# A change to a kernel

A Trainium2 kernel in raw Bass. Each change is traced through the code before it is run; then its result is given, and at the end why.

## The inputs

From the reference program:

~~~python
D_MODEL = 1024
BATCH = 1
SEQ = 2048
DEPTH = 1
D_MIX = D_MODEL
POOL_WINDOWS = (2, 4, 8, 16)
N_POOL_GROUPS = len(POOL_WINDOWS)
POOL_WIDTH = D_MIX // 4
POOL_GROUP = POOL_WIDTH // N_POOL_GROUPS
DIFF_WIDTH = D_MIX // 2
DIFF_HEAD_DIM = 64
DIFF_HEADS = DIFF_WIDTH // (2 * DIFF_HEAD_DIM)
SB_WIDTH = D_MIX - POOL_WIDTH - DIFF_WIDTH
SB_HEAD_DIM = 64
SB_HEADS = SB_WIDTH // SB_HEAD_DIM
D_IN = POOL_WIDTH + 3 * DIFF_WIDTH + 3 * SB_WIDTH
D_FF = -(-(8 * D_MODEL) // (3 * 256)) * 256
Q_BLOCK = 128
EPS = 1e-6
_first_inputs = first_inputs
_narrow_inputs = first_inputs
CHUNK = 128
MIX_WIDTH = D_MODEL
GMLP_WIDTH = MIX_WIDTH // 2
GMLP_GROUP_DIM = 128
N_GMLP_GROUPS = GMLP_WIDTH // GMLP_GROUP_DIM
RET_WIDTH = MIX_WIDTH - GMLP_WIDTH
RET_HEAD_DIM = 128
N_RET_HEADS = RET_WIDTH // RET_HEAD_DIM
ROPE_THETA = 10000.0
PROJ_SIZES = [GMLP_WIDTH, GMLP_WIDTH, GMLP_WIDTH, RET_WIDTH, RET_WIDTH, RET_WIDTH, RET_WIDTH]
PROJ_WIDTH = sum(PROJ_SIZES)
def setup_inputs(seed=0):
    out = dict(first_inputs(seed))
    for name, value in second_inputs(seed + 1).items():
        if name != "x":
            out[name + "_2"] = value
    return out
def setup_inputs(seed=0):
    import zlib
    import numpy as np
    out = dict(_drawn_inputs(seed))
    spreads = {}
    factors = {'lam_q1': 8.0, 'g_pre_2': 2.8, 'ret_gn_g_2': 2.67}
    for name, (base, spread) in spreads.items():
        noise = np.random.default_rng([zlib.crc32(name.encode()), seed]).standard_normal(out[name].shape)
        drawn = base * np.exp(spread * noise) if base else spread * noise
        out[name] = __import__('jax').numpy.asarray(drawn.astype(out[name].dtype))
    for name, factor in factors.items():
        out[name] = (out[name] * factor).astype(out[name].dtype)
    return out
~~~

## The kernel

This version passes the check below. Parts that the changes do not touch are left out, as marked.

~~~python
import itertools
import math
from collections import deque
from contextlib import ExitStack
import numpy as np
import concourse.bass as bass
from concourse import mybir
F32 = mybir.dt.float32
FR = mybir.dt.float32r
I32 = mybir.dt.int32
BF = mybir.dt.bfloat16
ACT = mybir.ActivationFunctionType
ALU = mybir.AluOpType
AX = mybir.AxisListType.X
S = 2048
D = 1024
CT = 512
NC = S // CT
# ... lines 19 to 55 left out
    for _ in range(3):
# ... lines 57 to 65 left out
    def inc(self, name, event, by=1):
        if name not in self.sems:
            self.sems[name] = self.ctx.enter_context(self.nc.semaphore(name))
        self.count[name] = self.count.get(name, 0) + by
        self.at[event] = (name, self.count[name])
        return self.sems[name], by
    def landed(self, name, event):
        return self.inc(name, event, 16)
# ... lines 74 to 80 left out
        self.engine, self.sig, self.seen = engine, sig, {}
    def wait_ge(self, *event):
        if isinstance(self.engine, Counting):
            return
        name, value = self.sig.at[event]
        if self.seen.get(name, 0) < value:
            self.engine.wait_ge(self.sig.sems[name], value)
            self.seen[name] = value
class Ring:
    def __init__(self, n, held=()):
        self.held = [()] * n
        self.n = 0
        for i, h in enumerate(held):
            self.held[i] = tuple(h)
    def take(self, *freed):
        i = self.n % len(self.held)
        self.n += 1
        before, self.held[i] = self.held[i], freed
        return i, before
    def skip(self, n):
        self.n += n
    def all_held(self):
        return tuple(e for h in self.held for e in h)
# ... lines 104 to 130 left out
KEPT = 2 * NC * len(blocks_in())
SPLIT = KEPT + 2 * len(blocks_chunk())
# ... lines 133 to 144 left out
def order_of_work():
    steps = []
    do = steps.append
# ... lines 148 to 153 left out
    def rstd(stream, key, n, c0, width, after, src="ss"):
# ... lines 155 to 157 left out
    def projections():
        bank = Ring(4)
# ... lines 160 to 173 left out
        def flush(held=0, kps=range(4)):
# ... lines 175 to 221 left out
        def norm_scale(nm, c, g, engines, after=()):
# ... lines 223 to 232 left out
        def f_block(w, rd, first, done, joint=False, ready=False):
# ... lines 234 to 267 left out
        def t_block(ws, rd, dones, ahead=None, parts=(range(8),), ready=False):
            for g in range(2):
                if g and late:
                    flush(0, (3,) if ready else range(4))
                for w, done in zip(ws, dones):
                    u = unit()
                    b, before = bank.take(done("frees", g, u, None))
                    for v in range(2):
# ... lines 276 to 284 left out
                        last = ahead and g and w == ws[-1]
# ... lines 286 to 349 left out
        for _ in range(2):
# ... lines 351 to 356 left out
        ada = itertools.chain(ada_steps(), gw_steps())
# ... lines 358 to 370 left out
        for c in range(NC):
            rd = ("n1", c)
            late.append(lambda held, kps, c=c, rd=rd, free=big_free[1]: turn_round(rd, 1, scaled("n1", c, 1), "n1", free, None, held, kps))
            for nblk, (kind, c0, idx) in enumerate(blocks_in()):
                w = next_weights((c, nblk) != (0, 0))
                if (c, nblk) == (0, 0):
                    first_norm(1)
                    split_half()
# ... lines 379 to 385 stand in the diff
                    for cost in t_block([w], rd, [done], turn_next(c) if nblk == 9 else None):
                        if nblk >= 1 and (c, nblk) >= (0, 4):
                            next(ada, None)
                        yield cost
                    us = mm["n"] - 2, mm["n"] - 1
                else:
                    def done(what, f, u, b):
                        nonlocal us_all
                        if what == "frees":
                            return ("uc", u) if kind == "u" else ("ql", u)
# ... lines 396 to 453 left out
        for c in range(NC):
# ... lines 455 to 534 left out
            for kind, g in ffn_order():
                if kind == "g":
                    w = next_weights()
                    held = []
# ... lines 539 to 627 left out
            def ret_turn(h, buf):
                def turned():
                    nonlocal ret_after
                    _, before = turns.take(("rq", c, h))
                    _, before2 = keys.take(("rk", c, h))
                    do(("ret_turn", c, h, buf, before + before2, ret_after or small_first))
                    ret_after = (("ro", c, h),)
                return turned
            def ret_steps(h, bufs, toks):
                def scores():
                    _, before = turns.take(("rm", c, h))
                    _, before2 = keys.take(("rst", c, h, 3))
                    do(("ret_scores", c, h, bufs, before + before2, toks[1]))
                def out():
                    _, before = turns.take(("rc", c, h))
                    _, before2 = keys.take(("rc", c, h))
                    do(("ret_out", c, h, bufs, before + before2))
                def gate():
# ... lines 646 to 665 left out
            for nun, (kind, idx, req) in enumerate(units):
                bufs, last, own = [], [], deque()
                count, total = 0, 8 * len(req)
                ends = nun == len(units) - 1
                def taken(i):
# ... lines 671 to 677 left out
                    gate = kind == "g" and i == 2
# ... lines 679 to 743 left out
            def out_taken(i):
                def done(what, tile, u, b):
# ... lines 746 to 751 left out
                    if i and tile % 2:
                        rstd("proj", ("out", c, g), 2, 2 * g, 1024, [("sq", "out", c, s) for s in (2 * g, 2 * g + 1)])
                        for s in (2 * g, 2 * g + 1):
# ... lines 755 to 757 left out
                            if c < NC - 1:
                                stored_out.append(("load_x", "y", c + 1, s, (("fz", c, s),)))
                            after(8 if c < NC - 1 else 0, *stored_out)
# ... lines 761 to 763 left out
            ahead = (lambda kps: turn_round(("y", c + 1), 0, (("y", c + 1, 0),), "y", big_free[0], None, 2, kps)) if c < NC - 1 else None
            yield from t_wide(wide_weights(), rd, out_taken(1), ahead)
            rows_free = (("fy", c, 3),)
            pace[0] = 1.0
            gb_free = tuple(("out", c, t) for t in range(4)) + (("sq", "out", c, 3),)
# ... lines 769 to 775 stand in the diff
        tiles = [(c, j, qt) for c, j in heads for qt in range(4)]
        blocks_kv = [(c, j, kb) for c, j in heads for kb in (range(c + 1) if j < 4 else range(c, -1, -1))]
        loaded = {"k": 0, "v": 0, "q": 0}
        released = {"k": [], "v": [], "q": []}
        kslot, vslot, qslot = {}, {}, {}
        order = {"k": (kslot, blocks_kv, 4), "v": (vslot, blocks_kv, 4), "q": (qslot, tiles, 3)}
# ... lines 782 to 813 left out
        def in_halves(n, fn, first=False):
# ... lines 815 to 823 left out
        def scores(c, x, r):
            b, before = sring.take(("ex", x["x"], r) if x["j"] < 4 else ("sz", x["x"], r))
            do(("scores", c, x["x"], r, x["j"], x["qt"], x["kb"], x["w"], kslot[c, x["j"], x["kb"]],
                qslot[c, x["j"], x["qt"]], b, before))
            if r:
                if x["qt"] == 3:
                    released["k"].append(("sc", x["x"], r))
                if x["last"]:
                    released["q"].append(("sc", x["x"], r))
                load_ahead()
# ... lines 834 to 843 stand in the diff
                    load_ahead()
                if x["last"]:
# ... lines 846 to 852 stand in the diff
            j, qt = x["j"], x["qt"]
            do(("fold_out", c, x["x"], r, j, qt, fold_after[qt % 2]))
            fold_after[qt % 2] = (("ot", c, j, qt),)
            def turn_back():
                _, before = tring.take(("o2", c, j, qt))
                do(("turn_out", c, j, qt, before))
                do(("take_turned", c, j, qt, ob_after[j % 2]))
                if qt == 3:
# ... lines 861 to 870 stand in the diff
        m_after = {m: () for m in range(4)}
        for c in range(NC):
            yield "proj", c
# ... lines 874 to 877 left out
            def soft_exp(x, r):
# ... lines 879 to 892 left out
            for j in range(4):
                for qt in range(4):
                    tile = []
                    for kb in range(nc):
                        x = dict(j=j, qt=qt, g=4 * j + qt, kb=kb, w=CT if kb < c else 128 * qt + 128, first=kb == 0,
                                 last=kb == c, x=xid, p=[], b=[])
                        xid += 1
                        m = x["g"] % 4
                        for r in range(2):
# ... lines 902 to 904 left out
                            if r == 0:
                                tile.append(x)
                                if x["last"]:
# ... lines 908 to 910 left out
                                in_halves(2 * lag + 2, lambda x=x: weigh(c, x, 0, 128), True)
                            yield from half(softmax_cost(c, x["w"]) / 2)
            while any(soon):
# ... lines 914 to 919 stand in the diff
            def sb_scan(x, carry):
                x["c"], cbefore = cslot.take(("sz", x["x"], x["r"]))
                do(("sb_scan", x["x"], x["r"], x["w"], x["b"], x["a"], x["c"], cbefore, x["first"],
                    None if x["first"] else (carry["x"], carry["c"])))
            behind = {}
            for j in (4, 5):
                for qt in range(4):
                    for kb in range(nc)[::-1]:
                        for r in range(2):
                            x = dict(j=j, qt=qt, kb=kb, w=CT if kb < c else 128 * qt + 128, first=kb == c, last=kb == 0, x=xid, r=r)
                            x["b"] = scores(c, x, r)
                            sb_logs(x)
                            in_halves(1, lambda x=x, carry=behind.get(r): sb_scan(x, carry))
                            in_halves(3, lambda x=x: do(("sb_weights", x["x"], x["r"], x["w"], x["a"])))
# ... lines 934 to 936 left out
                            for _ in range(2):
                                yield from half(sticks_cost(c, x["w"]) / 2)
                        xid += 1
# ... lines 940 to 945 stand in the diff
    pace = [1.0]
    wants = [None]
    rate = sum(attention_cost(c) for c in range(NC)) / 1940.0
# ... lines 949 to 974 left out
        if start is None and kv_first and 0 in proj_done:
# ... lines 976 to 978 left out
    for _, late_steps in chores:
        steps.extend(late_steps)
    return steps
def build(nc, I, const, out, scr):
    with ExitStack() as ctx:
        def sbt(name, n, dt=F32, stack=ctx):
            return stack.enter_context(nc.sbuf_tensor(name, [128, n], dt))
# ... lines 986 to 989 left out
        with ExitStack() as lay:
            W5 = sbt("W5", 2048, FR, lay)
        RAW = sbt("RAW", 3072)
        CB = sbt("CB", 640)
        ST = sbt("ST", 512)
        GROW = sbt("GROW", 256)
        ROW = sbt("ROW", 1024)
        SM = sbt("SM", 592)
        with ExitStack() as lay:
            KV = sbt("KV", 8192, FR, lay)
# ... lines 1000 to 1005 stand in the diff
            STG = sbt("STG", 4096, FR, lay)
        with ExitStack() as lay:
            AT = sbt("AT", 4096, FR, lay)
        GB = sbt("GB", 4608)
        PS = [ctx.enter_context(nc.psum_tensor(f"PS{i}", [128, 512], F32)) for i in range(8)]
# ... lines 1011 to 1050 left out
        ACC = KVF[:, 4096:7168]
        ADA = [KVF[:, 7168:8192], KVF[:, 2048:3072]]
        ONEM = KVF[:, 3072:3200]
        NU = CT + 16
        pua = [XH[:, NU * f:NU * f + NU] for f in range(2)]
# ... lines 1056 to 1062 stand in the diff
        def ev(i):
            return GB[:, 2048 + 256 * i:2048 + 256 * i + 256]
        gwraw, gwmade = GB[:, 4352:4480], GB[:, 4480:4608]
# ... lines 1066 to 1088 left out
        def stage(s):
            return STG[:, 1024 * s:1024 * s + 512], STG[:, 1024 * s + 512:1024 * s + 1024]
        def keys_of(kb):
            return KV[:, 2048 * kb:2048 * kb + 1024]
        def values_of(kb):
            return KV[:, 2048 * kb + 1024:2048 * kb + 2048]
        def queries(s):
# ... lines 1096 to 1101 stand in the diff
            return PP[:, 3072 + 256 * (qt % 2):3328 + 256 * (qt % 2)]
        def gated(s):
            return XS[:, 512 * s:512 * s + 512]
# ... lines 1105 to 1108 left out
        def outs_of(j):
            return OB[:, 512 * (j % 2):512 * (j % 2) + 512]
# ... lines 1111 to 1124 left out
        inc, landed = sig.inc, sig.landed
        def tensor_program(pe):
# ... lines 1127 to 1162 left out
            def gemm_w(u, w, t, j, b, before, rd):
# ... lines 1164 to 1166 left out
                qh, ql = half_of(2 * w + j)
# ... lines 1168 to 1189 left out
            def turn_x(rd, g, ks, b, before, made, kind, free, evs):
                for e in before + made:
                    on.wait_ge(*e)
                on.wait_ge("first")
# ... lines 1194 to 1212 left out
            def scores(c, x, r, j, qt, kb, w, ks, q, b, before):
                for e in before:
                    on.wait_ge(*e)
                on.wait_ge("k", c, j, kb)
# ... lines 1217 to 1222 left out
            def turn_p(x, r, w, p, made, bbefore):
                on.wait_ge(*made)
                for e in bbefore:
                    on.wait_ge(*e)
                src = probs(p)
# ... lines 1228 to 1250 stand in the diff
                on.wait_ge("th", x, r)
                on.wait_ge("tl", x, r)
                vv = values_of(vs).rearrange("p (t r m) -> p t r m", t=4, r=2)
                pp = turned_both(s)
                o = PS[7][:, 256 * r:256 * r + 256].rearrange("p (a q) -> p a q", a=2)
                for i in range(w // 128):
                    m = pe.matmul(o, vv[:, i, r, :], pp[:, :, 128 * i:128 * i + 128],
                                  start=first and i == 0 and r == 0, stop=last and i == w // 128 - 1, skip_group_check=True)
                m.then_inc(*inc("weighed", ("pv", x, r)))
            def turn_out(c, j, qt, before):
                on.wait_ge("of", c, j, qt)
# ... lines 1262 to 1266 left out
            def ada_cols(b, before):
                for e in before:
                    on.wait_ge(*e)
                for n in range(2):
                    on.wait_ge("ada", 7, n)
# ... lines 1272 to 1275 left out
            def ada_rows(bb):
                on.wait_ge("ada", 7, 2)
# ... lines 1278 to 1336 left out
        def scalar_program(act):
# ... lines 1338 to 1344 left out
            def split_w(n, slot_free):
# ... lines 1346 to 1348 left out
                act.activation(half_of(n)[0], rawp(n), ACT.Copy).then_inc(*inc("w_hi", ("w_hi", n)))
            def square(nm, c, t, src, to, col, after):
                for e in after:
                    on.wait_ge(*e)
                dst = junk if to == "junk" else xs[:, t, :]
# ... lines 1354 to 1381 left out
            def turn_x(rd, g, ks, b, before, made, kind, free, evs):
                for e in free:
                    on.wait_ge(*e)
                for i, k in enumerate(ks):
                    hi = bigh[:, k, 256 * g:256 * g + 256]
# ... lines 1387 to 1390 left out
                    else:
# ... lines 1392 to 1394 left out
                        else:
                            on.wait_ge("first")
# ... lines 1397 to 1400 left out
                            m = act.activation(hi, src, ACT.Identity, scale=scale_col(kind, k))
                    m.then_inc(*inc("x_hi", ("xh", rd, g, k)))
            def store_qk(c, u, kind, b, s, sbefore, ft):
                on.wait_ge("mm", u)
                for e in sbefore:
                    on.wait_ge(*e)
                act.activation(stage(s)[0], PS[b][:, :], ACT.Identity,
                               scale=0.125 if kind == "q" else 1.0).then_inc(*inc("qkv_hi", ("qh", u)))
            def store_v(c, u, b, s, sbefore, ft, g):
# ... lines 1410 to 1416 stand in the diff
            def put_qk(c, u, kind, s, ft):
                on.wait_ge("qh", u)
                on.wait_ge("ql", u)
                for a, src in enumerate(stage(s)):
                    for r in range(2):
                        rows = src[64 * r:64 * r + 64, :].bitcast(F32)
                        if kind == "q":
                            act.dma_start(QS[ft, 4 * c:4 * c + 4, :, a, r, :].rearrange("q d t -> d q t"),
                                          rows.rearrange("d (q t) -> d q t", q=4)).then_inc(*landed(f"s_st{s}", ("qst", u)))
                        else:
# ... lines 1427 to 1440 stand in the diff
            def soft_exp(x, r, m, kb, w, b, s, before, m_after):
                nm, sm, _ = norm_cols(m, 4 * r + kb, 1)
                on.wait_ge("mx", x, r)
# ... lines 1444 to 1446 left out
            def soft_factors(c, g, m, nk, x):
# ... lines 1448 to 1451 left out
                                   bias=SC2[:, 4 * m + r:4 * m + r + 1]).then_inc(*inc("p_factor", ("gf", c, g, r)))
            def split_p(x, r, w, s, sbefore):
                on.wait_ge("tp", x, r)
# ... lines 1455 to 1460 stand in the diff
                for e in before:
                    on.wait_ge(*e)
                act.activation(a, PS[4 + b][:, 0:w], ACT.Abs).then_inc(*inc("sb_log", ("sab", x, r)))
# ... lines 1464 to 1467 left out
            def sb_weights(x, r, w, a_):
# ... lines 1469 to 1471 left out
            def head_square(c, j, made, used):
                n = 4 if j < 4 else 8
                en = 512 // n
# ... lines 1475 to 1484 left out
            def gate(c, held, s, before):
# ... lines 1486 to 1491 left out
            def up(c, u, b, s, f, gu, a, at_free):
                on.wait_ge("up", u)
                for e in at_free:
                    on.wait_ge(*e)
                act.activation(at[a][:, 0, f, :], gated(s), ACT.Copy).then_inc(*inc("act_hi", ("ah", u)))
            def ada(g, n, na):
# ... lines 1498 to 1507 left out
            def take_p(u, b, buf, g, after):
# ... lines 1509 to 1511 left out
                act.activation(pbv(buf)[:, 2 * g:2 * g + 2, :], two(b), ACT.Copy).then_inc(*inc("p_taken", ("pc", u)))
# ... lines 1513 to 1524 left out
            def ret_turn(c, h, B, before, read):
# ... lines 1526 to 1528 left out
                act.activation(qT, PS[2][:, :], ACT.Copy).then_inc(*inc("ret_qk", ("rq", c, h)))
                act.activation(kT, PS[3][:, :], ACT.Copy).then_inc(*inc("ret_qk", ("rk", c, h)))
            def take_o(c, u, b, t, n0, after):
                on.wait_ge("mm", u)
                for e in after:
                    on.wait_ge(*e)
# ... lines 1535 to 1541 stand in the diff
                    mine[kind](*a)
        def vector_program(dve):
            on = Waits(dve, sig)
            def start():
                dve.memset(ONE, 1.0).then_inc(*inc("lam_step", ("one",)))
            def constants():
# ... lines 1548 to 1550 left out
                dve.reduce_sum(LAME[:, 0:1], LAMV[:, 0:64], AX).then_inc(*inc("lam_step", ("lam1",)))
# ... lines 1552 to 1555 left out
                dve.reduce_sum(LAME[:, 1:2], LAMV[:, 0:64], AX).then_inc(*inc("lam_step", ("lam2",)))
# ... lines 1557 to 1562 left out
            def rstd(key, n, c0, width, after, src, used):
# ... lines 1564 to 1567 left out
                dve.tensor_scalar(v, s, 1.0 / width, EPS, ALU.mult, ALU.add).then_inc(*inc("norm_step", ("var",) + key))
# ... lines 1569 to 1573 left out
                dve.tensor_scalar(t, t, -0.5, 1.5, ALU.mult, ALU.add).then_inc(*inc("norm_step", ("y3",) + key))
# ... lines 1575 to 1589 left out
            def rstd_pair(c, g, used):
# ... lines 1591 to 1596 left out
                dve.tensor_scalar(v1, s1, 1.0 / 1024, EPS, ALU.mult, ALU.add).then_inc(*inc("norm_step", ("v1",) + key))
                dve.tensor_scalar(tv, s2, 1.0 / 1024, None, ALU.mult).then_inc(*inc("norm_step", ("v2",) + key))
                on.wait_ge("v2", *key)
                dve.scalar_tensor_tensor(v2, v1, EPS, tv, ALU.mult, ALU.add).then_inc(*inc("norm_step", ("var",) + key))
# ... lines 1601 to 1605 left out
                dve.tensor_scalar(t_, t_, -0.5, 1.5, ALU.mult, ALU.add).then_inc(*inc("norm_step", ("y3",) + key))
# ... lines 1607 to 1616 left out
            def turn_x(rd, g, ks, b, before, made, kind, free, evs):
                los = [bigl[:, k, 256 * g:256 * g + 256] for k in ks]
                his = [bigh[:, k, 256 * g:256 * g + 256].bitcast(F32) for k in ks]
                if kind == "pre":
                    on.wait_ge("xp", rd, g, ks[-1])
                    on.wait_ge("mod")
                    for i, k in enumerate(ks):
                        for e in evs[i][1]:
                            on.wait_ge(*e)
                        dve.tensor_scalar(ev(evs[i][0]), PS[b][:, 256 * i:256 * i + 256], GPC[:, k:k + 1], SHC[:, k:k + 1], ALU.mult,
                                          ALU.add).then_inc(*inc("x_out", ("xe", rd, g, k)))
# ... lines 1628 to 1639 left out
            def store_u(c, u, b, s, sbefore, f):
                on.wait_ge("mm", u)
                for e in sbefore:
                    on.wait_ge(*e)
                dve.tensor_copy(stage(s)[0].bitcast(F32), PS[b][:, :]).then_inc(*inc("u_out", ("uc", u)))
            def store_qk(c, u, kind, b, s, sbefore, ft):
                hi, lo = stage(s)
                on.wait_ge("qh", u)
# ... lines 1648 to 1653 stand in the diff
            def pool_load(c, u_stored, free):
                for e in free:
                    on.wait_ge(*e)
                dve.memset(pw, 0.0).then_inc(*inc("pool_step", ("pwz", c)))
            def pool_sums(c, f):
# ... lines 1659 to 1664 left out
                    while w < hi_w:
                        dst, s0 = pbuf[(n + 1) % 2], 2 * w - 1
                        if n:
                            on.wait_ge("ps", c, f, n, 0)
                        dve.tensor_tensor(dst[:, s0:NU], src[:, s0:NU], src[:, s0 - w:NU - w],
                                          ALU.add).then_inc(*inc("pool_step", ("ps", c, f, n + 1, 0)))
# ... lines 1671 to 1673 left out
                        for part, at_w in enumerate((lo_w, hi_w)):
                            if w == at_w:
                                on.wait_ge("ps", c, f, n, 0)
                                rows = slice(64 * part, 64 * part + 64)
                                dve.tensor_copy(pl[rows, :], dst[rows, 16:NU]).then_inc(*inc("pool_step", ("pc", c, f, part)))
# ... lines 1679 to 1687 left out
            def pool_mix(c, f, b, before):
                on.wait_ge("pm", c, f)
                dve.tensor_copy(pua[f][:, 0:CT], PS[b][:, :]).then_inc(*inc("pool_out", ("po", c, f)))
            def soft_max(x, r, m, kb, w, b, last, m_after):
                on.wait_ge("sc", x, r)
                nm, _, _ = norm_cols(m, 4 * r + kb, 1)
# ... lines 1694 to 1699 left out
                dve.tensor_reduce(nm, PS[4 + b][:, 0:w], AX, ALU.max, negate=True).then_inc(*inc("row_max", ("mx", x, r)))
            def soft_factors(c, g, m, nk, x):
# ... lines 1702 to 1704 left out
                dve.tensor_reduce(sc[:, 0:2], nm, AX, ALU.min).then_inc(*inc("soft_step", ("gm", c, g)))
            def soft_finish(c, g, m, nk):
# ... lines 1707 to 1711 left out
                dve.reduce_sum(sc[:, 2:4], sm, AX).then_inc(*inc("soft_step", ("g2", c, g)))
# ... lines 1713 to 1718 left out
            def combine(x, c, g, m, kb, w, p):
                q = 8 * m + kb + 4
                on.wait_ge("pw", x)
                on.wait_ge("g5", c, g)
                dve.scalar_tensor_tensor(probs(p[0])[:, 0:w], probs(p[1])[:, 0:w], MX[:, q:q + 1], probs(p[0])[:, 0:w], ALU.mult,
                                         ALU.add).then_inc(*inc("combined", ("cmb", x)))
            def split_p(x, r, w, s, sbefore):
# ... lines 1726 to 1738 stand in the diff
                on.wait_ge("pv", x, r)
                for e in before:
                    on.wait_ge(*e)
                dve.tensor_reduce(dst, src.rearrange("p r a q -> p r q a"), AX, ALU.add).then_inc(*inc("o_step", ("of", c, j, qt)))
            def take_turned(c, j, qt, O_before):
                dst = outs_of(j)[:, 128 * qt:128 * qt + 128].rearrange("p (r e) -> p r e", r=2)
                src = PS[6][:, 0:256].rearrange("p (r a e) -> p r a e", r=2, a=2)
                on.wait_ge("ot", c, j, qt)
                for e in O_before:
                    on.wait_ge(*e)
                dve.tensor_reduce(dst, src.rearrange("p r a e -> p r e a"), AX, ALU.add).then_inc(*inc("o_step", ("o2", c, j, qt)))
            def sb_scan(x, r, w, b, a_, cs, cbefore, first, carry):
# ... lines 1751 to 1753 left out
                dve.scalar_tensor_tensor(a, z, 0.0, a, ALU.max, ALU.add).then_inc(*inc("sb_step", ("sp", x, r)))
# ... lines 1755 to 1767 left out
                dve.tensor_tensor_scan(o[:, ::-1], ONE.broadcast_to([128, w]), a[:, ::-1], init, ALU.mult,
                                       ALU.add).then_inc(*inc("sb_step", ("ss", x, r)))
# ... lines 1770 to 1776 left out
            def add_out(c, u, b, t, n0):
                on.wait_ge("mm", u)
                on.wait_ge("x", "y", c, t)
                dst = xh[:, t, n0:n0 + 512]
                dve.tensor_tensor(dst, PS[b][:, :], dst, ALU.add).then_inc(*inc("residual", ("res", u)))
            def up(c, u, b, s, f, gu, a, at_free):
                on.wait_ge("mm", u)
                on.wait_ge("sg", gu)
                dve.tensor_tensor(gated(s), PS[b][:, :], gated(s), ALU.mult).then_inc(*inc("upped", ("up", u)))
# ... lines 1786 to 1790 left out
            def ada(g, n, na):
# ... lines 1792 to 1794 left out
                if g == 0:
                    dve.tensor_scalar(acc, a, CC[:, 0:1], None, ALU.mult).then_inc(*inc("ada_step", ("ada", g, n)))
                else:
                    on.wait_ge("ada", g - 1, n)
                    dve.scalar_tensor_tensor(acc, a, CC[:, g:g + 1], acc, ALU.mult, ALU.add).then_inc(*inc("ada_step", ("ada", g, n)))
            def ada_cols(b, before):
# ... lines 1801 to 1803 left out
                dve.tensor_tensor(SHC, SHC, MODC[:, 0:8], ALU.add).then_inc(*inc("ada_step", ("shc",)))
                dve.tensor_tensor(SCC, SCC, MODC[:, 8:16], ALU.add).then_inc(*inc("ada_step", ("scc0",)))
# ... lines 1806 to 1965 left out
        def gpsimd_program(pool):
            on = Waits(pool, sig)
            def split_w(n, slot_free):
                on.wait_ge("w_hi", n)
                for i in range(2):
                    hi, lo = [a[:, 512 * i:512 * i + 512] for a in half_of(n)]
                    pool.tensor_tensor(lo, rawp(n)[:, 512 * i:512 * i + 512], hi.bitcast(F32),
                                       ALU.subtract).then_inc(*inc("w_lo", ("w_lo", n, i)))
            def turn_x(rd, g, ks, b, before, made, kind, free, evs):
# ... lines 1975 to 1977 left out
                hi, lo = bigh[:, k, 256 * g:256 * g + 256], bigl[:, k, 256 * g:256 * g + 256]
# ... lines 1979 to 1991 left out
            def up(c, u, b, s, f, gu, a, at_free):
                hi, lo = at[a][:, 0, f, :], at[a][:, 1, f, :]
# ... lines 1994 to 2004 left out
        def sync_program(sp):
# ... lines 2006 to 2008 left out
            def constants_first(i):
                if i:
                    sp.dma_start(G1C, col(I["norm1_g"][0, :]), allow_slow_non_contiguous=True).then_inc(*landed("s_first", ("first",)))
                else:
                    sp.dma_start(CB[:, :], const[:, 0:640]).then_inc(*landed("s_first", ("first",)))
# ... lines 2014 to 2025 left out
            def constants():
# ... lines 2027 to 2030 left out
                for f in range(2):
                    sp.dma_start(US[f, :, 0:16], GB[:, 4096:4112]).then_inc(*landed("s_us", ("zero", f)))
# ... lines 2033 to 2052 left out
            def keep_w(n):
                on.wait_ge("w_lo", n, 1)
                s = half_place(n)
                sp.dma_start(WS[n - KEPT, :, :], place_of(n).bitcast(F32)).then_inc(*landed(f"s_keep{s}", ("kept", n)))
            def fetch_w(n, after):
                for e in after:
                    on.wait_ge(*e)
                first = KEPT + (n - KEPT) % (SPLIT - KEPT)
                on.wait_ge("kept", first)
                s = half_place(n)
                sp.dma_start(place_of(n).bitcast(F32), WS[first - KEPT, :, :]).then_inc(
                    *landed(f"s_fetch{s}", ("fetched", n)))
            def pool_load(c, u_stored, free):
# ... lines 2066 to 2072 left out
                for f in range(2):
                    sp.dma_start(pua[f], US[f, :, CT * c:CT * c + NU]).then_inc(*landed("s_u", ("ul", c, f)))
                sig.at["pwl", c] = sig.at["ul", c, 1]
            def pool_store(c):
                for f in range(2):
                    on.wait_ge("po", c, f)
                    sp.dma_start(ys_v[:, 4 * c:4 * c + 4, 128 * f:128 * f + 128],
                                 pua[f][:, 0:CT].rearrange("p (t e) -> p t e", t=4)).then_inc(*landed("s_us", ("pst", c)))
            def load_k(c, j, kb, s, after):
                for e in after:
                    on.wait_ge(*e)
                sp.dma_start(keys_of(s).bitcast(F32), KS[j, kb, :, :, :].rearrange("p r t -> p (r t)")).then_inc(
                    *landed(f"s_k{s}", ("k", c, j, kb)))
# ... lines 2086 to 2093 stand in the diff
                for d in range(2):
                    sp.dma_start(queries(s)[64 * d:64 * d + 64, :].bitcast(F32),
                                 QS[j, 4 * c + qt, :, :, :, :].rearrange("d a r t -> d (a r t)")).then_inc(
                                     *landed(f"s_q{s}", ("q", c, j, qt)))
            def store_head(c, j):
                on.wait_ge("fm", c, j)
                sp.dma_start(ys_v[:, 4 * c:4 * c + 4, 256 + 128 * j:384 + 128 * j],
                             outs_of(j).rearrange("p (t e) -> p t e", t=4)).then_inc(*landed(f"s_o{j % 2}", ("yst", c, j)))
# ... lines 2102 to 2106 left out
            def load_ada(g, n, na):
                if na >= 2:
                    on.wait_ge("ada", (na - 2) // 3, (na - 2) % 3)
# ... lines 2110 to 2114 left out
            def ada_rows(bb):
                on.wait_ge("gp", 1)
                sp.dma_start(GP[0:1, :], ROW[0:1, :]).then_inc(*landed("s_gp", ("gps",)))
# ... lines 2118 to 2122 left out
            def load_tables(c, after):
# ... lines 2124 to 2130 left out
                sp.dma_start(GB[:, 4096:4608], GWS[:, :, :].rearrange("p g t -> p (g t)")).then_inc(*landed("s_r2", ("r2l", c)))
# ... lines 2132 to 2135 left out
            def store_tables():
                on.wait_ge("cs")
                for i, a in enumerate((cos_all, sin_all)):
                    sp.dma_start(TB[i, :, :], a).then_inc(*landed("s_tab", ("tables",)))
# ... lines 2140 to 2143 left out
            def make_gw(g, b, before):
                on.wait_ge("gwm", g)
                sp.dma_start(GWS[:, g, :], gwmade).then_inc(*landed("s_gws", ("gws", g)))
# ... lines 2147 to 2180 left out
        def _(e):
            tensor_program(e)
        @block.scalar
        def _(e):
            scalar_program(e)
        @block.vector
        def _(e):
            vector_program(e)
        @block.gpsimd
        def _(e):
            gpsimd_program(e)
        @block.sync
        def _(e):
# ... lines 2194 to 2197 left out
def kernel(**inputs):
# ... lines 2199 to 2202 left out
    for name in _INS:
        a = np.ascontiguousarray(inputs[name])
        arrays[f"in_{name}"] = a
        aps[name] = nc.dram_tensor(f"in_{name}", a.shape, mybir.dt.from_np(a.dtype), kind="ExternalInput").ap()
    arrays["shape_constants"] = shape_constants()
# ... lines 2208 to 2214 stand in the diff
    r = run_bass_kernel_spmd(nc, [arrays], core_ids=[0])
    return r.results[0]["out_0"]
~~~

## The check

Each version is built for the chip and then run in the instruction-level simulator with its race detector on. The run must end, and the outputs must be finite and agree with the reference within bounds. A version can fail by a data race, a semaphore race, a deadlock, NaN or inf, wrong values, a read of memory that it has not written, or a refusal by the build. The simulator fills memory that was never written with NaN and refuses most reads of bytes that still belong to an earlier tile.

## Change 1, to the kernel above

~~~diff
--- before.py
+++ after.py
@@ -379,7 +379,7 @@
                 if kind == "v":
                     def done(what, g, u, b):
                         if what == "frees":
-                            return ("ql", u)
+                            return ("ql" if idx == 2 else "qh", u)
                         s, before = staged.take(("qst", u))
                         do(("store_v", c, u, b, s, before, 2 * idx, g))
                         put_later(("put_v", c, u, s, 2 * idx, g))
@@ -769,7 +769,7 @@
     def attention():
         sring, tring, oring = Ring(2), Ring(1), Ring(1)
         pch = Ring(10, [(("tables",),)] * 10)
-        pt = Ring(2)
+        pt = Ring(4)
         ob_after = [(), ()]
         fold_after = [(), ()]
         heads = [(c, j) for c in range(NC) for j in range(6)]
@@ -834,10 +834,11 @@
             return b
         def weigh(c, x, r, en):
             o_before = ()
+            j, qt = x["j"], x["qt"]
             if x["first"] and r == 0:
-                _, o_before = oring.take(("o2" if en == 128 else "of", c, x["j"], x["qt"]))
-            do(("pv" if en == 128 else "pv_sb", c, x["x"], r, x["j"], x["qt"], x["kb"], x["w"], x["s"], vslot[c, x["j"], x["kb"]], en, x["first"],
-                x["last"], o_before))
+                _, o_before = oring.take(("o2" if en == 128 else "of", c, j, qt))
+            do(("pv" if en == 128 else "pv_sb", c, x["x"], r, j, qt, x["kb"], x["w"], x["s"], vslot[c, j, x["kb"]],
+                x["first"], x["last"], o_before))
             if r == 128 // en - 1:
                 if x["qt"] == 3:
                     released["v"].append(("pv", x["x"], r))
@@ -846,7 +847,7 @@
                     take = take_out if en == 128 else fold_out
                     (take(c, x, r, en) if c == 0 else in_halves(1, lambda: take(c, x, r, en), True))
         def take_out(c, x, r, en):
-            do(("take_out", c, x["x"], r, x["j"], x["qt"], en, ob_after[x["j"] % 2]))
+            do(("take_out", c, x["x"], r, x["j"], x["qt"], ob_after[x["j"] % 2]))
             if x["qt"] == 3:
                 in_halves(1, lambda: finish_head(c, x["j"]))
         def fold_out(c, x, r, en):
@@ -861,10 +862,10 @@
                     in_halves(1, lambda: finish_head(c, j))
             in_halves(FB, turn_back)
         def turn(x, r, src, made):
-            b, bbefore = tring.take(("tl", x["x"], r))
+            b, bbefore = tring.take(("tl", x["x"], r) if x["j"] > 3 else ("tw", x["x"]))
             x["s"], sbefore = pt.take(("pv", x["x"], r))
             do(("turn_p", x["x"], r, x["w"], src, made, bbefore))
-            do(("split_p", x["x"], r, x["w"], x["s"], sbefore))
+            do(("split_p" if x["j"] > 3 else "keep_p", x["x"], r, x["w"], x["s"], sbefore))
         yield "proj", 0
         load_ahead()
         yield 8.0
@@ -914,6 +915,7 @@
                 yield from half(0.8)
             aslot, cslot = Ring(6, pch.held[:6]), Ring(3, pch.held[7:])
             fold_after[0] = fold_after[1] = pch.held[6]
+            pt = Ring(2, [pt.held[2 * i] + pt.held[2 * i + 1] for i in range(2)])
             def sb_logs(x):
                 x["a"], before = aslot.take(("tp", x["x"], x["r"]))
                 do(("sb_logs", x["x"], x["r"], x["w"], x["b"], x["a"], before))
@@ -940,6 +942,7 @@
             while any(soon):
                 yield from half(0.8)
             pch = Ring(10, aslot.held + [fold_after[0] + fold_after[1]] + cslot.held)
+            pt = Ring(4, [pt.held[i // 2] for i in range(4)])
             att_done.add(c)
     proj, att = projections(), attention()
     spent = {"proj": 0.0, "att": 0.0, "paced": 0.0}
@@ -1000,6 +1003,8 @@
         KVF = sbt("KVF", 8192)
         QQ = sbt("QQ", 1536, FR)
         PP = sbt("PP", 5120)
+        with ExitStack() as lay:
+            PTW = sbt("PTW", 2048, F32, lay)
         PT = sbt("PT", 2048, FR)
         OB = sbt("OB", 1024)
         with ExitStack() as lay:
@@ -1056,7 +1061,7 @@
         pbuf = [XH[:, NU * (2 + f):NU * (3 + f)] for f in range(2)]
         pls = [XH[:, 4 * NU + CT * f:4 * NU + CT * f + CT] for f in range(2)]
         pw = XH[:, 4096 - 256:4096]
-        QS, KS, VS, US, YS, GP, GWS, WS, TB = [scr[n] for n in ("QS", "KS", "VS", "US", "YS", "GP", "GWS", "WS", "TB")]
+        QS, KS, VS, VW, US, YS, GP, GWS, WS, TB = [scr[n] for n in ("QS", "KS", "VS", "VW", "US", "YS", "GP", "GWS", "WS", "TB")]
         x_v = I["x"][0, :, :].rearrange("(t p) d -> p t d", p=128)
         o_v = out[0, :, :].rearrange("(t p) d -> p t d", p=128)
         ys_v = YS.rearrange("(t p) d -> p t d", p=128)
@@ -1096,6 +1101,10 @@
             return QQ[:, 512 * s:512 * s + 512]
         def turned(s):
             return PT[:, 1024 * s:1024 * s + 512], PT[:, 1024 * s + 512:1024 * s + 1024]
+        def whole(s):
+            return PTW[:, 512 * s:512 * s + 512]
+        def whole_values_of(kb):
+            return KVF[:, 2048 * kb + 1024:2048 * kb + 1536]
         def turned_both(s):
             return PT[:, 1024 * s:1024 * s + 1024].rearrange("p (a t) -> p a t", a=2)
         def folded(qt):
@@ -1228,23 +1237,17 @@
                 for i in range(w // 128):
                     m = pe.transpose(PS[6][:, 128 * i:128 * i + 128], src[:, 128 * i:128 * i + 128], ident)
                 m.then_inc(*inc("p_turned", ("tp", x, r)))
-            def pv(c, x, r, j, qt, kb, w, s, vs, en, first, last, o_before):
+            def pv(c, x, r, j, qt, kb, w, s, vs, first, last, o_before):
                 on.wait_ge("v", c, j, kb)
                 for e in o_before:
                     on.wait_ge(*e)
-                on.wait_ge("th", x, r)
-                on.wait_ge("tl", x, r)
-                vv = values_of(vs).rearrange("p (t a e) -> p t a e", t=4, a=2)
-                hi, lo = turned(s)
-                e0 = en * r
-                o = PS[7][:, 128 * r:128 * r + 2 * en]
+                on.wait_ge("tw", x)
+                vv = whole_values_of(vs).rearrange("p (t e) -> p t e", t=4)
                 for i in range(w // 128):
-                    pe.matmul(o, hi[:, 128 * i:128 * i + 128], vv[:, i, :, e0:e0 + en], start=first and i == 0 and r == 0,
-                              stop=False, skip_group_check=True)
-                    m = pe.matmul(o[:, 0:en], lo[:, 128 * i:128 * i + 128], vv[:, i, 0, e0:e0 + en], start=False,
+                    m = pe.matmul(PS[7][:, 0:128], whole(s)[:, 128 * i:128 * i + 128], vv[:, i, :], start=first and i == 0,
                                   stop=last and i == w // 128 - 1, skip_group_check=True)
                 m.then_inc(*inc("weighed", ("pv", x, r)))
-            def pv_sb(c, x, r, j, qt, kb, w, s, vs, en, first, last, o_before):
+            def pv_sb(c, x, r, j, qt, kb, w, s, vs, first, last, o_before):
                 on.wait_ge("v", c, j, kb)
                 for e in o_before:
                     on.wait_ge(*e)
@@ -1410,7 +1413,8 @@
                 on.wait_ge("mm", u)
                 for e in sbefore:
                     on.wait_ge(*e)
-                act.activation(stage(s)[0], PS[b][:, :], ACT.Copy).then_inc(*inc("qkv_hi", ("qh", u)))
+                to = stage(s)[0] if ft == 4 else stage(s)[0].bitcast(F32)
+                act.activation(to, PS[b][:, :], ACT.Copy).then_inc(*inc("qkv_hi", ("qh", u)))
             def put_u(c, u, s, f):
                 on.wait_ge("uc", u)
                 act.dma_start(US[f, :, 16 + CT * c:16 + CT * c + CT], stage(s)[0].bitcast(F32)).then_inc(*landed(f"s_st{s}", ("ust", u)))
@@ -1427,14 +1431,16 @@
                             act.dma_start(KS[ft, c, 64 * a:64 * a + 64, r, :], rows).then_inc(*landed(f"s_st{s}", ("qst", u)))
             def put_v(c, u, s, ft, g):
                 on.wait_ge("qh", u)
+                if ft < 4:
+                    for f in range(2):
+                        view = stage(s)[0].rearrange("p (u n) -> p u n", u=2)[:, :, 128 * f:128 * f + 128]
+                        act.dma_start(VW[ft + f, c, :, 2 * g:2 * g + 2, :], view.bitcast(F32)).then_inc(*landed(f"s_st{s}", ("qst", u)))
+                    return
                 on.wait_ge("ql", u)
                 for a, src in enumerate(stage(s)):
                     for f in range(2):
                         view = src.rearrange("p (u n) -> p u n", u=2)[:, :, 128 * f:128 * f + 128]
-                        if ft < 4:
-                            act.dma_start(VS[ft + f, c, :, 2 * g:2 * g + 2, a, :], view.bitcast(F32)).then_inc(*landed(f"s_st{s}", ("qst", u)))
-                            continue
-                        by_head = VS[ft + f, c, :, :, :, :].rearrange("p t a e -> p (t a e)").rearrange("p (t r a e) -> p t r a e", t=4, r=2, a=2)
+                        by_head = VS[f, c, :, :, :, :].rearrange("p t a e -> p (t a e)").rearrange("p (t r a e) -> p t r a e", t=4, r=2, a=2)
                         for i in range(2):
                             act.dma_start(by_head[:, 2 * g + i, :, a, :],
                                           view[:, i, :].rearrange("p (r e) -> p r e", r=2).bitcast(F32)).then_inc(*landed(f"s_st{s}", ("qst", u)))
@@ -1455,6 +1461,11 @@
                 for e in sbefore:
                     on.wait_ge(*e)
                 act.activation(turned(s)[0][:, 0:w], PS[6][:, 0:w], ACT.Copy).then_inc(*inc("p_hi", ("th", x, r)))
+            def keep_p(x, r, w, s, sbefore):
+                on.wait_ge("tp", x, r)
+                for e in sbefore:
+                    on.wait_ge(*e)
+                act.activation(whole(s)[:, 0:w], PS[6][:, 0:w], ACT.Copy).then_inc(*inc("p_hi", ("tw", x)))
             def sb_logs(x, r, w, b, a_, before):
                 a = probs(a_)[:, 0:w]
                 on.wait_ge("sc", x, r)
@@ -1535,7 +1546,7 @@
                 act.activation(og[:, t, n0:n0 + 512], PS[b][:, :], ACT.Copy).then_inc(*inc("o_taken", ("oc", u)))
             mine = dict(start=start, constants=constants, split_w=split_w, square=square, rstd=rstd, rstd_pair=rstd_pair, scale=scale,
                         turn_x=turn_x, store_qk=store_qk, store_v=store_v, put_u=put_u, put_qk=put_qk, put_v=put_v,
-                        soft_exp=soft_exp, soft_factors=soft_factors, split_p=split_p, sb_logs=sb_logs, sb_weights=sb_weights, head_square=head_square, gate=gate, up=up, ada=ada,
+                        soft_exp=soft_exp, soft_factors=soft_factors, split_p=split_p, keep_p=keep_p, sb_logs=sb_logs, sb_weights=sb_weights, head_square=head_square, gate=gate, up=up, ada=ada,
                         rotary_tables=rotary_tables, take_p=take_p, take_g=take_g, ret_gate=ret_gate, ret_turn=ret_turn, take_o=take_o)
             for kind, *a in steps:
                 if kind in mine:
@@ -1648,6 +1659,8 @@
                 dve.scalar_tensor_tensor(lo, PS[b][:, :], 0.125 if kind == "q" else 1.0, hi.bitcast(F32), ALU.mult,
                                          ALU.subtract).then_inc(*inc("qkv_lo", ("ql", u)))
             def store_v(c, u, b, s, sbefore, ft, g):
+                if ft < 4:
+                    return
                 hi, lo = stage(s)
                 on.wait_ge("qh", u)
                 dve.tensor_tensor(lo, PS[b][:, :], hi.bitcast(F32), ALU.subtract).then_inc(*inc("qkv_lo", ("ql", u)))
@@ -1726,13 +1739,12 @@
                 hi, lo = [a[:, 0:w] for a in turned(s)]
                 on.wait_ge("th", x, r)
                 dve.tensor_tensor(lo, PS[6][:, 0:w], hi.bitcast(F32), ALU.subtract).then_inc(*inc("p_lo", ("tl", x, r)))
-            def take_out(c, x, r, j, qt, en, O_before):
-                dst = outs_of(j)[:, 128 * qt:128 * qt + 128]
-                src = PS[7][:, 0:256].rearrange("p (a e) -> p e a", a=2)
+            def take_out(c, x, r, j, qt, O_before):
                 on.wait_ge("pv", x, r)
                 for e in O_before:
                     on.wait_ge(*e)
-                dve.tensor_reduce(dst, src, AX, ALU.add).then_inc(*inc("o_step", ("o2", c, j, qt)))
+                dve.tensor_copy(outs_of(j)[:, 128 * qt:128 * qt + 128],
+                                PS[7][:, 0:128]).then_inc(*inc("o_step", ("o2", c, j, qt)))
             def fold_out(c, x, r, j, qt, before):
                 dst = folded(qt).rearrange("p (r q) -> p r q", r=2)
                 src = PS[7][:, :].rearrange("p (r a q) -> p r a q", r=2, a=2)
@@ -2086,8 +2098,11 @@
             def load_v(c, j, kb, s, after):
                 for e in after:
                     on.wait_ge(*e)
-                sp.dma_start(values_of(s).bitcast(F32), VS[j, kb, :, :, :, :].rearrange("p t a e -> p (t a e)")).then_inc(
-                    *landed(f"s_v{s}", ("v", c, j, kb)))
+                if j < 4:
+                    sp.dma_start(whole_values_of(s), VW[j, kb, :, :, :].rearrange("p t e -> p (t e)")).then_inc(*landed(f"s_v{s}", ("v", c, j, kb)))
+                else:
+                    sp.dma_start(values_of(s).bitcast(F32), VS[j - 4, kb, :, :, :, :].rearrange("p t a e -> p (t a e)")).then_inc(
+                        *landed(f"s_v{s}", ("v", c, j, kb)))
             def load_q(c, j, qt, s, after):
                 for e in after:
                     on.wait_ge(*e)
@@ -2208,7 +2223,7 @@
     const = nc.dram_tensor("shape_constants", [128, C_END], F32, kind="ExternalInput").ap()
     out = nc.dram_tensor("out_0", [1, S, D], F32, kind="ExternalOutput").ap()
     scr = {}
-    for name, shape in (("QS", [6, 16, 64, 2, 2, 128]), ("KS", [6, NC, 128, 2, CT]), ("VS", [6, NC, 128, 4, 2, 128]),
+    for name, shape in (("QS", [6, 16, 64, 2, 2, 128]), ("KS", [6, NC, 128, 2, CT]), ("VS", [2, NC, 128, 4, 2, 128]), ("VW", [4, NC, 128, 4, 128]),
                         ("US", [2, 128, S + 16]), ("YS", [S, D]), ("GP", [1, D]), ("GWS", [128, 4, 128]), ("WS", [SPLIT - KEPT, 128, 2048]), ("TB", [2, 128, 1024])):
         scr[name] = nc.dram_tensor("scratch_" + name, shape, F32, kind="Internal").ap()
     build(nc, aps, const, out, scr)
~~~

### Trace

1. Hunks in order.
- `done("frees")` for kind v: PSUM bank freed by `ql` if `idx == 2`, else by `qh`.
- `pt` becomes `Ring(4)` for softmax heads.
- `weigh`, `take_out`: argument `en` dropped from the steps.
- `turn`: `tring` (PS[6]) freed by `("tw", x)` for j ≤ 3; new step `keep_p`.
- `pt` recut to 2 slots before the sb heads and back to 4 after them.
- `PTW` [128, 2048] F32 in a `lay` stack closed just before `PT`.
- New DRAM scratch `VW`; views `whole(s)`, `whole_values_of(kb)`.
- PE `pv`: one F32 matmul per block into `PS[7][:, 0:128]`, waits `tw`.
- ACT `store_v` writes `stage(s)[0].bitcast(F32)` when ft ≠ 4; `put_v` stores to `VW` for ft < 4; `VS[f]` for ft = 4; `keep_p` added on semaphore `p_hi`.
- DVE `store_v` returns early for ft < 4; `take_out` becomes a copy.
- SP `load_v` split on j < 4; `VS` shrinks to 2 heads, `VW` is [4, NC, 128, 4, 128].

2. Bank release. For idx 0, 1 (ft = 0, 2) DVE no longer reads `PS[b]`, so ACT's copy is the only reader and `("qh", u)` is raised by it. For idx 2 (ft = 4) DVE's subtract waits `qh` and raises `ql`. No `ql` exists for ft < 4; `put_v` returns before `on.wait_ge("ql", u)`. The other users of `ql`, for the q and k blocks, are printed: `done("frees")`, `put_qk` and DVE's `store_qk`. The removed DVE block carried only the wait on `qh`.

3. Staging and DRAM indices. ft = 0, f = 0, 1 gives `VW[0]`, `VW[1]`; ft = 2 gives `VW[2]`, `VW[3]`. The view is [128, 2, 128] and `VW[ft+f, c, :, 2g:2g+2, :]` is [128, 2, 128]; g = 0, 1 fill all four token tiles. `("qst", u)` now counts two DMAs on `s_st{s}`; `landed` overwrites `at[event]` with the count after the second, so the wait covers both, and the next writer of slot s waits for it via `staged.take(("qst", u))`. For ft = 4, `VS[f]` with f = 0, 1 is read back as `VS[j - 4]` for j = 4, 5, matching the old `VS[4 + f]`. Both DMA sides are F32, so no cast on the ACT or SP queue.

4. Value slots. `whole_values_of(kb)` is `KVF[:, 2048kb+1024 : 2048kb+1536]`. `KV` is allocated in a closed `lay` directly before `KVF`, both 8192 wide, so the range is the first half of `values_of(kb)`; keys at 2048kb..+1024 are untouched. Is slot reuse ordered? `load_v` waits `after`, drawn from `released["v"]`, which holds `("pv", x, r)` at qt = 3; this is unchanged and `pv` still raises it on its last matmul. `ACC`, `ADA`, `ONEM` overlap the value slots as before, and the new range is a subset of the old one.

5. Does a PE read come under a name that never wrote the bytes? Softmax heads: `load_v` writes under `KVF` and `pv` reads under `KVF`; `keep_p` writes `PTW[:, 512s:512s+w]` and `pv` reads blocks up to w. Sb heads write and read `KV` and `PT`. Each reader follows a write under its own name. `stage(s)[0]` is written and read under `STG`, 512 columns. The hi half only is read for ft < 4, so the unwritten lo half is never touched.

6. Space. `PTW` is released at the end of its `with`, and `PT` of equal size (8 KiB per partition) takes the same place. No growth.

7. The `pt` ring by hand. `whole(0)`, `whole(1)` occupy columns 0..1023, the bytes of `turned(0)`; `whole(2)`, `whole(3)` those of `turned(1)`. The recut `pt.held[2*i] + pt.held[2*i+1]` gives sb slot 0 the `pv` events of whole slots 0, 1 and slot 1 those of 2, 3. The return `pt.held[i // 2]` gives whole slots 0, 1 the last `pv_sb` on `turned(0)` and 2, 3 that on `turned(1)`. For c = 0 there are 16 softmax turns, slots 0,1,2,3 four times; sb turns 2·4·1·2 = 16. For c = 3, 64 and 64. Each new ring starts at n = 0 with the held events carried, so the starting slot is immaterial. ACT's `split_p` waits `sbefore` before writing hi, and DVE's lo write waits `th`, so it inherits that order. Both recuts follow `while any(soon)`, which flushes the delayed turns; `turn` is nested in `attention` and sees the rebound `pt`.

8. PS[6]. `turn_p` waits `bbefore`, now `("tw", x)` for a softmax predecessor, raised by `keep_p`, the sole reader of the bank there. Is `("tw", x)` unique without r? `weigh(c, x, 0, 128)` runs once per x and `combine` merges both maps, so one turn per x, r = 0; the call itself is left out. `p_hi` is incremented only by ACT, in its strict FIFO, so `th` and `tw` counts interleave in program order. ACT's neighbours of `keep_p` touch `probs` and PS[4+b], not `PTW`; the previous write to the same `PTW` slot is ordered through `pv`, which waited on `tw`.

9. PS[7] accumulation. For tile (j, qt), kb = 0, i = 0 has `start=True`, which by the Trainium skill, "PSUM — Partial Sum Buffer", clears the written bits of the whole bank on the written quadrants; all 128 partitions are written, columns 0..127 overwrite, later blocks add. c = 0, qt = 0: w = 128, one matmul with start and stop. c = 3, qt = 3: 16 matmuls. `o_before` holds `o2` or `of` of the previous tile, and DVE's `take_out` waits `pv`, so TensorE and DVE never share the bank. The product is P^T block (keys × queries) as lhsT with `vv[:, i, :]` (keys × 128), giving queries × 128, the layout `outs_of(j)` expects. Plain F32 is no less precise than the hi/lo sum it replaces.

10. Operand legality. The `pv` matmul has F32 on both operands, N = 128, F32 PSUM output: legal, and `matmul` loads fp32 weights itself. Could the build object to F32-typed writes on bytes consumed as float32r? `PTW` and `KVF` are separate F32 tensors, read as F32. `STG` is an FR tensor written by ACT through `.bitcast(F32)`; DVE's `store_u` does this form already, and no printed matmul reads `stage(s)`. Whether the compiler follows aliased tensors for that check, the Trainium skill does not say. The ACT and DVE PSUM accesses are reads in F32.

11. Argument counts. `pv` and `pv_sb` take 12 arguments; the step passes c, x, r, j, qt, kb, w, s, vs, first, last, o_before: 12. `take_out` takes 6 and receives 6. `keep_p` takes 5, receives 5, and is entered in ACT's `mine`; other engines skip unknown kinds. `fold_out` is unchanged.

12. Weighing. No fault follows from the printed lines. The riskiest new access is ACT's write of `whole(s)` over bytes last read as `turned` by `pv_sb`, closed by `pt = Ring(4, [pt.held[i // 2] for i in range(4)])` together with the `sbefore` wait in `keep_p`. The remaining risk is a build refusal over the F32 and float32r aliasing. The version is expected to pass.

Verdict before the run: it passes the check (chance of passing: 80 in 100).

### Result

The version passed the check. It also gave the right result on a Trainium2 chip.

## Why change 1 passed

A near version failed with a data race:

~~~text
PsumBankConflict: PSUM bank conflict (core 0): PE WRITE(PS7) and the earlier DVE READ(PS7) both use PSUM bank 7, partitions 0-31, and nothing orders them: the earlier instruction is DVE instruction #265 and engine PE is only synchronized with DVE instructions through #261.
Prior Instruction I-31884 : DVE TensorCopy wait:S[weighed]>=1 out=[dt.float32@OB_set:[[1024, 128], [1, 128]]] in=[dt.float32@PS7_set:[[512, 128], [1, 128]]]  update:S[o_step]++1
[cut]
~~~

From that version to this one (the hunks that bear on the fault; 4 others are left out):

~~~diff
--- before.py
+++ after.py
@@ -768,10 +768,9 @@
             gb_free = tuple(("out", c, t) for t in range(4)) + (("sq", "out", c, 3),)
     def attention():
-        sring, tring, oring = Ring(2), Ring(1), Ring(4)
+        sring, tring, oring = Ring(2), Ring(1), Ring(1)
         pch = Ring(10, [(("tables",),)] * 10)
         pt = Ring(4)
         ob_after = [(), ()]
         fold_after = [(), ()]
-        in_bank = {}
         heads = [(c, j) for c in range(NC) for j in range(6)]
         tiles = [(c, j, qt) for c, j in heads for qt in range(4)]
@@ -838,6 +837,6 @@
             j, qt = x["j"], x["qt"]
             if x["first"] and r == 0:
-                in_bank[j, qt], o_before = oring.take(("o2" if en == 128 else "of", c, j, qt))
-            do(("pv" if en == 128 else "pv_sb", c, x["x"], r, j, qt, x["kb"], x["w"], x["s"], vslot[c, j, x["kb"]], in_bank[j, qt],
+                _, o_before = oring.take(("o2" if en == 128 else "of", c, j, qt))
+            do(("pv" if en == 128 else "pv_sb", c, x["x"], r, j, qt, x["kb"], x["w"], x["s"], vslot[c, j, x["kb"]],
                 x["first"], x["last"], o_before))
             if r == 128 // en - 1:
@@ -1248,8 +1245,8 @@
                 vv = whole_values_of(vs).rearrange("p (t e) -> p t e", t=4)
                 for i in range(w // 128):
-                    m = pe.matmul(PS[7][:, 128 * ob:128 * ob + 128], whole(s)[:, 128 * i:128 * i + 128], vv[:, i, :], start=first and i == 0,
+                    m = pe.matmul(PS[7][:, 0:128], whole(s)[:, 128 * i:128 * i + 128], vv[:, i, :], start=first and i == 0,
                                   stop=last and i == w // 128 - 1, skip_group_check=True)
                 m.then_inc(*inc("weighed", ("pv", x, r)))
-            def pv_sb(c, x, r, j, qt, kb, w, s, vs, ob, first, last, o_before):
+            def pv_sb(c, x, r, j, qt, kb, w, s, vs, first, last, o_before):
                 on.wait_ge("v", c, j, kb)
                 for e in o_before:
@@ -1743,10 +1740,10 @@
                 on.wait_ge("th", x, r)
                 dve.tensor_tensor(lo, PS[6][:, 0:w], hi.bitcast(F32), ALU.subtract).then_inc(*inc("p_lo", ("tl", x, r)))
-            def take_out(c, x, r, j, qt, ob, O_before):
+            def take_out(c, x, r, j, qt, O_before):
                 on.wait_ge("pv", x, r)
                 for e in O_before:
                     on.wait_ge(*e)
                 dve.tensor_copy(outs_of(j)[:, 128 * qt:128 * qt + 128],
-                                PS[7][:, 128 * ob:128 * ob + 128]).then_inc(*inc("o_step", ("o2", c, j, qt)))
+                                PS[7][:, 0:128]).then_inc(*inc("o_step", ("o2", c, j, qt)))
             def fold_out(c, x, r, j, qt, before):
                 dst = folded(qt).rearrange("p (r q) -> p r q", r=2)
~~~

The riskiest place is PS[7], where PE's `pv` accumulates and DVE's `take_out` copies out. `oring` stays `Ring(1)`, so `_, o_before = oring.take(("o2" if en == 128 else "of", c, j, qt))` hands each tile the read event of the tile before it. `pv` waits on `o_before` before its `start` matmul, and `take_out` waits on `("pv", x, r)`. The two engines therefore alternate on the bank.

The near version used `Ring(4)` and gave each tile `PS[7][:, 128 * ob:128 * ob + 128]`: four slices of 128 columns in one bank. The first four tiles of chunk 0 got an empty `o_before`, and the softmax tiles after them in that chunk waited only on the tile four back. The message names DVE's `TensorCopy` I-31884, waiting `S[weighed]>=1`, the first `take_out`. The PE write is likely the second tile's `pv` into columns 128..255, ordered after DVE only through #261, not #265.

The rule comes from the Trainium skill, "PSUM — Partial Sum Buffer": two engines on one bank and quadrant at once collide even on disjoint columns, so PSUM is guarded by bank, not by address. The message applies the same rule.

Another new hazard, `whole` over the bytes of `turned`, is closed by the two `pt` recuts and the `sbefore` waits in `keep_p` and `split_p`.

The trace in hindsight. The forecast was right. Step 9 holds the deciding fact: `o_before` carries the previous tile's `o2` or `of`, so PE and DVE never share PS[7]. Step 7's recut counts (16 and 16 turns at c = 0, 64 and 64 at c = 3) and step 11's argument counts (12, 6, 5) recount correctly. Step 12 ranked the `PTW` aliasing riskiest; the near version broke at PS[7]. Steps 4 and 8 rested on left-out lines (the source of `load_v`'s `after`, the call of `turn`), and steps 4, 6 and 7 on the allocator reusing a closed `lay`. The build and the chip run settle the float32r doubt of step 10.

To carry over. When a change narrows a matmul output so that several results would fit in one PSUM bank, check that the first matmul of each tile still waits on the last VectorE or ScalarE read of that bank, not merely of its own columns.
